# A change to a kernel

A Trainium2 kernel in raw Bass. Each change is traced through the code before it is run; then its result is given, and at the end why.

## The inputs

From the reference program:

~~~python
D_MODEL = 1024
BATCH = 1
SEQ = 1024
DEPTH = 2
CHUNK = 64
N_MIXERS = 2
POOL_WINDOWS = (2, 4, 8, 16)
N_POOL_GROUPS = len(POOL_WINDOWS)
POOL_GROUP = D_MODEL // N_POOL_GROUPS
N_HEADS = 8
HEAD_DIM = D_MODEL // N_HEADS
CONV_WIDTH = 4
D_FF = 4 * D_MODEL
RMS_EPS = 1e-6
PROJ_WIDTH = 4 * D_MODEL + 2 * N_HEADS
N_POOL_LAYERS = (DEPTH + 1) // 2
N_MLSTM_LAYERS = DEPTH // 2
kernel_name = "hybrid_pool_mlstm_sandwich_trunk"
_drawn_inputs = setup_inputs
def setup_inputs(seed: int = 0) -> dict:
    key = jax.random.key(seed)
    ks = jax.random.split(key, 20)
    nrm = jax.random.normal
    f32 = jnp.float32
    x = nrm(ks[0], (BATCH, SEQ, D_MODEL), f32)
    mix_pre_g = 1.0 + 0.02 * nrm(ks[1], (DEPTH, D_MODEL), f32)
    mix_post_g = 1.0 + 0.02 * nrm(ks[2], (DEPTH, D_MODEL), f32)
    ffn_pre_g = 1.0 + 0.02 * nrm(ks[3], (DEPTH, D_MODEL), f32)
    ffn_post_g = 1.0 + 0.02 * nrm(ks[4], (DEPTH, D_MODEL), f32)
    pool_w = nrm(ks[5], (N_POOL_LAYERS, N_POOL_GROUPS, POOL_GROUP, POOL_GROUP), f32) * POOL_GROUP ** -0.5
    pool_b = 0.02 * nrm(ks[6], (N_POOL_LAYERS, D_MODEL), f32)
    pool_scale = 1.0 + 0.1 * nrm(ks[7], (N_POOL_LAYERS, D_MODEL), f32)
    mlstm_w_in = nrm(ks[8], (N_MLSTM_LAYERS, D_MODEL, PROJ_WIDTH), f32) * D_MODEL ** -0.5
    mlstm_conv_w = nrm(ks[9], (N_MLSTM_LAYERS, CONV_WIDTH, 2 * D_MODEL), f32) * CONV_WIDTH ** -0.5
    mlstm_conv_b = 0.02 * nrm(ks[10], (N_MLSTM_LAYERS, 2 * D_MODEL), f32)
    mlstm_i_bias = 0.1 * nrm(ks[11], (N_MLSTM_LAYERS, N_HEADS), f32)
    mlstm_f_bias = (jnp.linspace(3.0, 6.0, N_HEADS, dtype=f32)[None, :]
                    + 0.1 * nrm(ks[12], (N_MLSTM_LAYERS, N_HEADS), f32))
    mlstm_head_norm_w = 1.0 + 0.02 * nrm(ks[13], (N_MLSTM_LAYERS, D_MODEL), f32)
    mlstm_w_out = nrm(ks[14], (N_MLSTM_LAYERS, D_MODEL, D_MODEL), f32) * D_MODEL ** -0.5
    mlp_w1 = nrm(ks[15], (DEPTH, D_MODEL, D_FF), f32) * D_MODEL ** -0.5
    mlp_w2 = nrm(ks[16], (DEPTH, D_FF, D_MODEL), f32) * D_FF ** -0.5
    return {"x": x, "mix_pre_g": mix_pre_g, "mix_post_g": mix_post_g,
            "ffn_pre_g": ffn_pre_g, "ffn_post_g": ffn_post_g,
            "pool_w": pool_w, "pool_b": pool_b, "pool_scale": pool_scale,
            "mlstm_w_in": mlstm_w_in, "mlstm_conv_w": mlstm_conv_w, "mlstm_conv_b": mlstm_conv_b,
            "mlstm_i_bias": mlstm_i_bias, "mlstm_f_bias": mlstm_f_bias,
            "mlstm_head_norm_w": mlstm_head_norm_w, "mlstm_w_out": mlstm_w_out,
            "mlp_w1": mlp_w1, "mlp_w2": mlp_w2}
def setup_inputs(seed=0):
    import zlib
    import numpy as np
    out = dict(_drawn_inputs(seed))
    spreads = {}
    factors = {'mix_post_g': 2.89,
     'ffn_pre_g': 9.132,
     'ffn_post_g': 8.855,
     'mlstm_conv_b': 8.0,
     'mlstm_i_bias': 64.0,
     'mlstm_head_norm_w': 26.815}
    for name, (base, spread) in spreads.items():
        noise = np.random.default_rng([zlib.crc32(name.encode()), seed]).standard_normal(out[name].shape)
        drawn = base * np.exp(spread * noise) if base else spread * noise
        out[name] = __import__('jax').numpy.asarray(drawn.astype(out[name].dtype))
    for name, factor in factors.items():
        out[name] = (out[name] * factor).astype(out[name].dtype)
    return out
~~~

## The kernel

This version passes the check below. Parts that the changes do not touch are left out, as marked.

~~~python
from contextlib import ExitStack
import numpy as np
import concourse.bass as bass
from concourse import mybir
ALU = mybir.AluOpType
ACT = mybir.ActivationFunctionType
F32 = mybir.dt.float32
F32R = mybir.dt.float32r
RADD = bass.bass_isa.ReduceOp.add
P = 128
D = 1024
SEQ = 1024
HALVES = 2
# ... lines 14 to 16 left out
HEADS = 8
# ... lines 18 to 28 left out
FT = 4
# ... lines 30 to 34 left out
PLAIN = 6
PAIRS = (F_TILES - PLAIN) // 2
# ... lines 37 to 46 left out
STEPS = HALVES * HEADS
# ... lines 48 to 83 left out
def heads_out(j):
    return j // FT - 1 if j > FT and j % FT == 1 else None
# ... lines 86 to 93 left out
def plan():
# ... lines 95 to 122 left out
        for half in range(HALVES):
# ... lines 124 to 127 left out
    def mlp(layer):
        for s in range(FRONT):
            part, f = s // PLAIN, s % PLAIN
            key = ("second", layer, 0, f) if part == 1 else ("first", layer, part // 2, f)
# ... lines 132 to 155 left out
    for j in range(STEPS):
# ... lines 157 to 162 left out
        for t in range(HEAD_BLOCKS):
            u = block(("head", j, t), D_HEAD + (j % HEADS) * HEAD_BLOCKS + t)
            group(("head", j, t), "act")
            ends(u)
    project_out(STEPS // FT - 1)
# ... lines 168 to 186 left out
def build(nc, x_in, x_tokens, weights, w_first, w_second, vecs_in, consts_in, bands_in, out):
    plan_ = plan()
    BLOCK, DRAM, GROUPS, EVAC, COUNT = (
# ... lines 190 to 195 left out
    with ExitStack() as ctx:
# ... lines 197 to 224 left out
        with ExitStack() as arena:
# ... lines 226 to 238 left out
            with ExitStack() as first:
                x_first = first.enter_context(nc.sbuf_tensor("x_first", [P, KT, T], F32))
# ... lines 241 to 244 left out
            hid_hi = sb1("hid_hi", [P, FT, T], F32R)
            hid_lo = sb1("hid_lo", [P, FT, T], F32R)
# ... lines 247 to 267 left out
            m_run = sb1("m_run", [HEADS, STEPS])
# ... lines 269 to 391 left out
        stored = {w: sem(f"x_stored_{w}") for w in ("first", "chain")}
# ... lines 393 to 446 left out
        def window_bank(half, k):
            if half == 0:
                return core[k % 3]
            return (core[0], core[1], core[2], bank[0], bank[1], bank[2], core[0], core[1])[k]
        def evacuated(eng, key):
            who, count = EVAC[GROUPS[key]]
            eng.wait_ge(evac_s[who], count)
        def block_row(n):
            return ROW[UNIT[n]] * T
        def plain_bank(layer, m):
            q = (POOL_GROUPS if layer == 0 else POOL_GROUPS + LSTM_GROUPS) + m
            return bank[q % BANKS]
        def plain_of_bank(layer, b, half):
            return max(m for m in range((half + 1) * PLAIN) if plain_bank(layer, m) is bank[b])
        def second_bank(d):
            return eight[(d + 4) % KT]
        def pair_banks(i):
            return bank[0:3] if i % 2 else core[0:3]
        SUM_ORDER = ("P4", "P6", "P7", "P5")
        SUM_OF = {"P6": "P6", "P7": "P7", "P5": "P4", "P3": "P5"}
        HELD = {"P1": A11, "P2": A12, "P4": A22, "P6": A11, "P7": A22, "P5": A21, "P3": A12}
        def sum_count(layer, kind, i):
            return (layer * len(SUM_ORDER) + SUM_ORDER.index(kind)) * PAIRS + i + 1
        def second_weight(n):
            kind, i = step_of(n)
            if n < AHEAD:
                return raw[:, n * T:(n + 1) * T]
            return w2[HELD[kind]][:, i, :]
        def bank_complete(eng, layer, kind, at, of):
            products = list(SECOND_ORDER)
            before = layer * (2 * (KT - 1) + NP * 3)
            if kind != "N0":
                before += KT - 1 + 3 * (NP if kind == "N1" else products.index(kind))
            if at < of - 1:
                eng.wait_ge(bank_done, before + at + 1)
            elif kind == "N0":
                eng.wait_ge(group_done, PLAIN_DONE[layer, 2 * PLAIN - 1])
            else:
                n = STEPS2 - 1 if kind == "N1" else (products.index(kind) + 1) * PAIRS - 1
                eng.wait_ge(group_done, STEP[layer, n][1])
        CHAIN_RUNS = (1, 2, 3, 4, 5, 6)
        CHAIN_SUMS = {1: 0, 2: 1, 3: 3, 4: 5, 5: 7, 6: 9}
        P7_AT, P5_AT, P3_AT, N1_AT = (SECOND_ORDER.index("P7") * PAIRS, SECOND_ORDER.index("P5") * PAIRS,
                                      SECOND_ORDER.index("P3") * PAIRS, NP * PAIRS)
        FIRST_SLOTS = {
            "root_post": {1: 1}, "recip_post": {1: 1},
            "residual": {2: (0, 1), 3: (2, 3), 4: (4, 5), 5: (6, 7)},
            "square": {2: (0,), 3: (1, 2), 4: (3, 4), 5: (5,), 6: (6, 7)},
            "add": {3: (0, 1), 4: (2, 3), 5: (4,), 6: (5, 6), 7: (7,)},
            "root_pre": {8: 1}, "recip_pre": {8: 1},
            "normed": {8: (0, 1, 2), 9: (3, 4, 5), 10: (6, 7)},
# ... lines 498 to 504 stand in the diff
                "post_add": {b + 1: (0, 1), b + 2: (2, 3), b + 3: (4, 5), b + 4: (6, 7)},
                "root_post": {b + 6: 1}, "recip_post": {b + 7: 1},
                "residual": {b + 8 + i: ks for i, ks in enumerate(SIX)},
                "square": {b + 9 + i: ks for i, ks in enumerate(SIX)},
                "add": {b + 10 + i: ks for i, ks in enumerate(SIX)},
                "root_pre": {b + 17: 1}, "recip_pre": {b + 18: 1},
                "normed": {b + 19 + i: (2 * i, 2 * i + 1) for i in range(4)},
                "high": {b + 20 + i: (2 * i, 2 * i + 1) for i in range(4)},
                "low": {b + 21 + i: (2 * i, 2 * i + 1) for i in range(4)},
            }
        LSTM_SLOTS = {3: lstm_slots(5), 4: lstm_slots(HEAD_BLOCKS * (HEADS + 1) + 1)}
        RESIDUAL_AT = (P3_AT - 1, P3_AT + 3, P3_AT + 4, P3_AT + 6, P3_AT + 7, P3_AT + 9, P3_AT + 10, P3_AT + 11)
        SECOND_SLOTS = {
            "post_square": {P7_AT + 2: (0,), P7_AT + 3: (1,), P7_AT + 4: (2,), P7_AT + 5: (3,),
                            P5_AT + 4: (4,), P5_AT + 5: (5,), P5_AT + 6: (6,), P5_AT + 7: (7,)},
            "post_add": {P7_AT + 3: (0,), P7_AT + 4: (1,), P7_AT + 5: (2,), P7_AT + 6: (3,),
                         P5_AT + 5: (4,), P5_AT + 6: (5,), P5_AT + 7: (6,), P5_AT + 8: (7,)},
            "root_post": {P3_AT - 2: 1}, "recip_post": {P3_AT - 2: 1},
            "residual": {at: (k,) for k, at in enumerate(RESIDUAL_AT)},
            "square": {at + 1: (k,) for k, at in enumerate(RESIDUAL_AT)},
            "add": {at + 2: (k,) for k, at in enumerate(RESIDUAL_AT)},
            "root_pre": {N1_AT + 1: 1}, "recip_pre": {N1_AT + 1: 1},
            "normed": {N1_AT + 1: (0, 1), N1_AT + 2: (2, 3), N1_AT + 3: (4, 5), N1_AT + 4: (6, 7)},
            "high": {N1_AT + 2: (0, 1), N1_AT + 3: (2, 3), N1_AT + 4: (4, 5), N1_AT + 5: (6, 7)},
            "low": {N1_AT + 3: (0, 1), N1_AT + 4: (2, 3), N1_AT + 5: (4, 5, 6, 7)},
        }
        @block.sync
        def _(sp):
            def split_done(u):
                sp.wait_ge(hi_ready, u + 1)
                sp.wait_ge(lo_ready, u + 1)
            def load(n):
                if n >= RAW:
                    split_done(UNIT[n - RAW])
                sp.dma_start(raw[:, (n % RAW) * BLK:(n % RAW + 1) * BLK], weights[DRAM[n]]).then_inc(raw_landed[n % RAW], 16)
            def loads(first, end):
                for n in range(first, end):
                    load(n)
            def pair_load(layer, i):
                if i == 1:
                    split_done(UNIT[BLOCK["first", layer, 1, PLAIN - 1]])
                elif i >= 2:
                    split_done(PAIR[layer, i - 2, "P4"][0])
                else:
                    sp.wait_ge(hn_ready, CHAIN["pool" if layer == 0 else "lstm", 1] + 1)
                sp.dma_start(pair_raw(i)[:, :], w_first[layer, i]).then_inc(pair_landed[i % 2], 16)
            def pair_store(layer, i):
                n = layer * PAIRS + i
                sp.wait_ge(h_sums, 4 * (n + 1))
                sp.dma_start(h_pair_dram[i], y[i % 2][:, 0:NP, :]).then_inc(pair_stored[i % 2], 16)
# ... lines 555 to 568 left out
            def mlp(layer):
                b0 = BLOCK["first", layer, 0, 0]
# ... lines 571 to 615 left out
            loads(BLOCK["gate", 0], BLOCK["first", 1, 0, 0])
# ... lines 617 to 628 left out
        def _(pe):
# ... lines 630 to 662 left out
            def window_tile(half, k):
# ... lines 664 to 668 left out
                elif half and k < 6:
                    bank_free(GROUPS["pool", 1, k - 3])
# ... lines 671 to 684 left out
            def pool_group(half, d):
                b, w = d // 4, d // 2
                split_ready(BLOCK["pool", b])
                g = GROUPS["pool", half, d]
# ... lines 689 to 693 left out
            def second_product(n0, g0, tile0):
                split_ready(n0)
                for ks in (range(FT - 1), [FT - 1]):
                    for d in range(2):
                        if ks[0] == 0:
                            bank_free(g0 + d)
                        o = bank[(g0 + d) % BANKS][:, :]
                        for k in ks:
                            if d == 0:
                                pe.wait_ge(hid_ready, tile0 + k + 1)
                            c = block_row(n0) + k * 2 * P + d * P
# ... lines 705 to 707 left out
                            last = nc.tensor.matmul(o, b, hid_hi[:, k, :], start=False, stop=(k == FT - 1))
                        if k == FT - 1:
                            last.then_inc(group_done, 1)
                for b in range(1, OUT_BLOCKS):
                    split_ready(n0 + b)
                    for d in range(2):
                        g = g0 + 2 * b + d
                        bank_free(g)
                        three_passes(g, block_row(n0 + b), lambda k: k * 2 * P + d * P,
                                     lambda k: hid_hi[:, k, :], lambda k: hid_lo[:, k, :], range(FT))
            def plain_first(layer, half):
# ... lines 719 to 721 left out
                for f in range(PLAIN):
                    n = BLOCK["first", layer, half, f]
# ... lines 724 to 828 left out
            def second(layer):
                for n in range(STEPS2):
# ... lines 831 to 837 left out
                    first, last = k == 0, k == (PLAIN if plain else PAIRS) - 1
# ... lines 839 to 842 left out
                    for d in ds:
                        if first:
# ... lines 845 to 848 left out
                        nc.tensor.matmul(o[:, :], a, hh, start=(fresh and first), stop=False, skip_group_check=True)
# ... lines 850 to 855 left out
            def out_piece(g, d, ks):
                n = BLOCK["out", g, d // 2]
                o = bank[GROUPS["out", g, d] % BANKS][:, :]
                if ks[0] == 0:
                    split_ready(n)
                    bank_free(GROUPS["out", g, d])
                for k in ks:
                    if d == 0:
                        pe.wait_ge(hid_ready, FT * g + k + 1)
# ... lines 865 to 868 left out
                    last = nc.tensor.matmul(o, b, hid_hi[:, k, :], start=False, stop=(k == FT - 1))
                if ks[-1] == FT - 1:
                    last.then_inc(group_done, 1)
            def last_head(j, g):
# ... lines 873 to 885 left out
                for d in range(4, KT):
                    out_piece(g, d, range(FT))
            def project(key, n, half):
                split_ready(n)
                bank_free(GROUPS[key])
                three_passes(GROUPS[key], block_row(n), lambda k: k * P,
# ... lines 892 to 899 left out
            def turn(j):
                pe.wait_ge(qk_ready, 2 * (j + 1))
                evacuated(pe, ("head", j, 2))
# ... lines 903 to 944 left out
            def lstm():
                pe.wait_ge(vecs_in_s, 32)
                for j in range(STEPS):
                    half = j // HEADS
                    g = heads_out(j)
                    if g is not None:
                        second_product(BLOCK["out", g, 0], GROUPS["out", g, 0], FT * g)
# ... lines 952 to 956 left out
                    for t, work in enumerate((turn, updates, numerators, turn_back)):
# ... lines 958 to 961 left out
                        project(("head", j, t), BLOCK["head", j, t], half)
# ... lines 963 to 966 left out
                last_head(STEPS - 1, STEPS // FT - 1)
# ... lines 968 to 1016 left out
        def xnew_store(eng, chain, k):
# ... lines 1018 to 1021 left out
            else:
                eng.dma_start(x_scratch[half, k], y[half][:, k, :]).then_inc(stored["chain" if chain else "first"], 16)
# ... lines 1024 to 1061 left out
        def _(act):
            steps = OwnSteps(act, act_own)
            def split_hi(n):
                if n >= NB:
                    return
                act.wait_ge(raw_landed[n % RAW], 16 * (n // RAW + 1))
                u = UNIT[n]
                if BEFORE[u]:
                    act.wait_ge(group_done, BEFORE[u])
                nc.scalar.copy(w_hi[:, ROW[u] * T:(ROW[u] + 2) * T],
                               raw[:, (n % RAW) * BLK:(n % RAW + 1) * BLK]).then_inc(hi_ready, 1)
# ... lines 1073 to 1160 left out
            def plain(layer):
                b0 = BLOCK["first", layer, 0, 0]
                for s in range(FRONT):
                    if s == 2 * PLAIN:
                        part_out(layer, range(BANKS))
                    if s + 1 < FRONT:
                        if s or not layer:
                            split_hi(b0 + s + 1)
# ... lines 1169 to 1234 left out
            def second_hi(layer, n):
                kind, i = step_of(n)
                u, _ = STEP[layer, n]
                if kind == "N1":
                    split_hi(BLOCK["second", layer, 1, i])
# ... lines 1240 to 1257 left out
            def second(layer):
# ... lines 1259 to 1264 left out
                split_hi(BLOCK["second", layer, 1, PLAIN - 1] + 1)
# ... lines 1266 to 1281 left out
                act.dma_start(row_scratch[half, 1], rows[64:64 + HEADS, :]).then_inc(rows_stored, 16)
            def tick(j, part):
                at = HEAD_BLOCKS * j + part
                chain_slot(3 if j < HEADS else 4, LSTM_SLOTS[3 if j < HEADS else 4], at)
            def out_copy(g, k):
                n = GROUPS["out", g, k]
                act.wait_ge(group_done, COUNT[n])
                nc.scalar.copy(y[g // 2][:, k, :], bank[n % BANKS][:, :]).then_inc(evac_s["act"], 1)
            def value_copy(j):
                act.wait_ge(group_done, COUNT[GROUPS["head", j, 2]])
                if j:
                    act.wait_ge(turned, j)
                nc.scalar.copy(vT[:, :], bank[GROUPS["head", j, 2] % BANKS][:, :]).then_inc(evac_s["act"], 1)
            def output_gate(j):
                act.wait_ge(group_done, COUNT[GROUPS["head", j, 3]])
                if j >= 2:
                    act.wait_ge(gated_ready, j - 1)
                nc.scalar.activation(oT[:, j % 2, :], bank[GROUPS["head", j, 3] % BANKS][:, :],
                                     ACT.Tanh, scale=0.5).then_inc(evac_s["act"], 1)
            def query(j):
                act.wait_ge(conv_ready, 2 * j + 1)
                if j >= 2:
                    act.wait_ge(qs_ready, j - 1)
                    act.wait_ge(turned, j - 1)
                nc.scalar.activation(qT[:, j % 2, :], win[:, 0, HALO:], ACT.Silu).then_inc(qk_ready, 1)
            def keys(j):
                act.wait_ge(conv_ready, 2 * j + 2)
                nc.scalar.activation(kT[:, :], win[:, 1, HALO:], ACT.Silu).then_inc(qk_ready, 1)
            def first_head():
                split_hi(BLOCK["gate", 0] + 1)
                split_hi(BLOCK["head", 0, 0] + 1)
                gates(0)
                split_hi(BLOCK["head", 0, 1] + 1)
                conv_input(0, 0)
                conv_input(0, 1)
                split_hi(BLOCK["head", 0, 2] + 1)
                value_copy(0)
                split_hi(BLOCK["head", 0, 3] + 1)
                gate_weights(0)
                output_gate(0)
                query(0)
                keys(0)
                tick(0, 2)
            def lstm():
                first_head()
                for j in range(1, STEPS + 1):
                    half = j // HEADS
                    g = heads_out(j)
                    if g is not None:
                        for b in range(OUT_BLOCKS):
                            split_hi(BLOCK["out", g, b] + 1)
# ... lines 1333 to 1338 stand in the diff
                        by_tokens(j - 1)
                        split_hi(BLOCK["out", STEPS // FT - 1, 1])
                        steps.finish(nc.scalar.activation(ssq[:, 1, 0:1], eps[:, :], ACT.Sqrt))
                        head_norm(j - 1)
                        continue
                    if j % HEADS == 0:
                        split_hi(BLOCK["gate", half] + 1)
                    split_hi(BLOCK["head", j, 0] + 1)
                    if j % HEADS == 0:
                        gates(half)
                    if j % HEADS == 1:
                        act.wait_ge(rows_stored, 32 * (half + 1))
                        rows_to_all(j - 1)
                    tick(j - 1, 3)
                    split_hi(BLOCK["head", j, 1] + 1)
# ... lines 1354 to 1371 stand in the diff
                g = STEPS // FT - 1
                for b in range(1, OUT_BLOCKS):
                    split_hi(BLOCK["out", g, b] + 1)
                for k in range(KT - 2):
                    post_square(5, k)
                split_hi(BLOCK["first", 1, 0, 1])
                for k in range(KT - 2, KT):
                    post_square(5, k)
            def conv_input(j, t):
                act.wait_ge(group_done, COUNT[GROUPS["head", j, t]])
                o = bank[GROUPS["head", j, t] % BANKS]
                tile, i = t * HEADS + j % HEADS, TAPS - 1
                if j:
                    act.wait_ge(conv_ready, 2 * j - 1 + t)
                    act.wait_ge(qk_ready, 2 * j - 1 + t)
                nc.scalar.activation(win[:, t, HALO:], o[:, :], ACT.Identity,
                                     bias=vecs[:, V_CONV_B + tile:V_CONV_B + tile + 1],
                                     scale=vecs[:, V_CONV_W + i * 2 * HEADS + tile:V_CONV_W + i * 2 * HEADS + tile + 1])
                nc.scalar.copy(craw[:, t, HALO:], o[:, :]).then_inc(evac_s["act"], 1)
            def rows_to_all(j):
                if j >= 2:
                    act.wait_ge(prob_ready, j - 1)
                    act.wait_ge(state_ready, j - 1)
                    act.wait_ge(qs_ready, j - 1)
                for r, dst in enumerate((mx_b, inter_b)):
                    act.dma_start(dst[:, j % 2, :],
                                  row_scratch[j // HEADS, r, j % HEADS:j % HEADS + 1, :].to_broadcast([P, T])
                                  ).then_inc(bcast_landed[j % 2], 16)
            def decay_matrix(j):
                h, head = j // HEADS, j % HEADS
                act.wait_ge(mm_ready, j + 1)
                act.wait_ge(gate_cols_ready, h + 1)
                for c in range(CPH):
                    s = slice(c * LC, (c + 1) * LC)
                    last = nc.scalar.activation(mx_b[:, j % 2, s], mx_b[:, j % 2, s], ACT.Exp,
                                                bias=cols[:, h, c, head:head + 1])
                last.then_inc(decays, 1)
            def by_tokens(j):
                h, head = j // HEADS, j % HEADS
                act.wait_ge(gate_cols_ready, h + 1)
                act.wait_ge(turned, j + 1)
                if j:
                    act.wait_ge(num_done, j)
                for c in range(CPH):
                    s = slice(c * LC, (c + 1) * LC)
                    last = nc.scalar.activation(kw[:, s], core[0][:, s], ACT.Copy,
                                                scale=cols[:, h, c, 32 + head:33 + head])
                last.then_inc(kw_ready, 1)
                nc.scalar.copy(v_tok[:, :, 0:HEAD_DIM],
                               core[1][:, :].rearrange("p (c d) -> p c d", c=CPH)).then_inc(vtok_ready, 1)
            def head_squares(j):
# ... lines 1423 to 1460 left out
            def pool_out(half, k):
                g = GROUPS["pool", half, k]
# ... lines 1463 to 1474 left out
            for b in range(POOL_BLOCKS):
                split_hi(b)
# ... lines 1477 to 1483 left out
            for k in range(KT):
                pool_out(0, k)
                act.wait_ge(evac_s["act"], EVAC[GROUPS["pool", 0, k]][1])
# ... lines 1487 to 1497 left out
            split_hi(POOL_BLOCKS)
# ... lines 1499 to 1509 left out
                second(layer)
                if layer == 0:
                    lstm()
            for at, k in enumerate(LAST_D):
                act.wait_ge(y_added, ADDS + ADD_END["P3"] + at + 1)
                square(NORMS - 1, k)
            root(norms.pop(0))
            for at, k in enumerate(k for k in range(KT) if k not in END_ADDED):
                act.wait_ge(end_done, at + 1)
                nc.scalar.copy(end_sq[:, k, :], last_bank(k)[:, :]).then_inc(end_taken, 1)
        @block.vector
        def _(dve):
            steps = OwnSteps(dve, dve_own)
            norms = [0, 1, 13]
            def split_lo(n):
                if n >= NB:
                    return
                u = UNIT[n]
                dve.wait_ge(hi_ready, u + 1)
                s = slice(ROW[u] * T, (ROW[u] + 2) * T)
                dve.tensor_tensor(w_lo[:, s], raw[:, (n % RAW) * BLK:(n % RAW + 1) * BLK],
                                  w_hi[:, s].bitcast(F32), ALU.subtract).then_inc(lo_ready, 1)
            def reciprocal_root(n):
                dve.wait_ge(std_ready, n + 1)
                dve.reciprocal(rstd[:, :], tot[:, :]).then_inc(rstd_ready, 1)
            def token_bands(half):
                dve.wait_ge(tok_std, half + 1)
                dve.wait_ge(bands_in_s, 16)
                s = slice(half * CPH, (half + 1) * CPH)
                steps.finish(dve.reciprocal(rs[:, s], ssq[:, 1, s]))
                if half:
                    dve.wait_ge(windows_done, KT)
                for c in range(CPH):
                    i = half * CPH + c
                    r = rs[:, i:i + 1]
                    ins = dve.tensor_scalar(band[c], band_consts[:, 0:B_FIRST], r, None, ALU.mult)
                    if i == 0:
                        steps.finish(ins)
                        ins = dve.tensor_scalar(
                            band[c].rearrange("p (w n) -> p w n", w=NW)[:, :, 0:HALO],
                            band_consts[:, B_FIRST:BANDS].rearrange("p (w n) -> p w n", w=NW),
                            r, None, ALU.mult)
                    if i == CPH - 1:
                        dve.tensor_scalar(halo_band.rearrange("p (w n) -> p w n", w=NW),
                                          band_consts[:, 0:B_FIRST].rearrange("p (w n) -> p w n", w=NW)[:, :, P:SPAN],
                                          r, None, ALU.mult).then_inc(halo_ready, 1)
                    ins.then_inc(bands_ready, 1)
            def pooled_low(half, k):
                at = KT * half + k
                dve.wait_ge(pooled_hi, at + 1)
                dve.scalar_tensor_tensor(out=XL(half, k), in0=window_bank(half, k)[:, :],
# ... lines 1561 to 1567 stand in the diff
                    for d in range(2):
                        k = 2 * b + d
                        g = g0 + k
                        if first:
                            continue
                        dve.wait_ge(group_done, COUNT[g])
# ... lines 1574 to 1579 stand in the diff
                    return
                if k > 1:
                    dve.wait_ge(chain_sum, 7 * m + k - 1)
                dve.tensor_tensor(acc[:, :], sq[:, 0, :] if k == 1 else acc[:, :], sq[:, k % 2, :],
                                  ALU.add).then_inc(chain_sum, 1)
                if k == KT - 1:
                    dve.wait_ge(chain_sum, 7 * (m + 1))
                    dve.sem_inc(acc_ready, 1)
            def chain_residual(chain, k):
                (_, half), post, _, _ = CHAINS[chain]
                at = KT * chain + k
                steps.finish(normed(dve, step_t[:, :], y[half][:, k, :], post + k))
                dve.wait_ge(xold_landed[at % 2], 16 * ((at - KT) // 2 + 1))
                dve.tensor_tensor(y[half][:, k, :], xold[:, at % 2, :], step_t[:, :], ALU.add).then_inc(xnew_ready, 1)
                dve.wait_ge(xnew_ready, at + 1)
                dve.sem_inc(xold_used, 1)
            def chain_normed(chain, k):
                (_, half), _, pre, _ = CHAINS[chain]
                at = KT * CHAIN_RUNS.index(chain) + k
                normed(dve, y[half][:, k, :], y[half][:, k, :], pre + k).then_inc(chain_hn, 1)
            def chain_low(chain, k):
                (_, half), _, _, _ = CHAINS[chain]
                at = KT * CHAIN_RUNS.index(chain) + k
                dve.wait_ge(chain_hi, at + 1)
                dve.wait_ge(chain_hn, at + 1)
                dve.tensor_tensor(XL(half, k), y[half][:, k, :], XH(half, k).bitcast(F32),
                                  ALU.subtract).then_inc(chain_lo, 1)
                if k == KT - 1:
                    dve.wait_ge(chain_lo, at + 1)
                    dve.sem_inc(hn_ready, 1)
            def chain_slot(chain, slots, at):
                _, _, pre, _ = CHAINS[chain]
                m = CHAIN_SUMS[chain]
                for k in slots.get("post_add", {}).get(at, ()):
                    chain_total(k, m)
                if at in slots["recip_post"]:
                    reciprocal_root(NORM_POST[chain])
                    dve.wait_ge(rstd_ready, NORM_POST[chain] + 1)
                if pre is not None:
                    for k in slots["add"].get(at, ()):
                        chain_total(k, m + (chain != 1))
                for k in slots["residual"].get(at, ()):
                    chain_residual(chain, k)
                if pre is None:
                    return
                if at in slots["recip_pre"]:
                    reciprocal_root(NORM_PRE[chain])
                    dve.wait_ge(rstd_ready, NORM_PRE[chain] + 1)
                    dve.wait_ge(stored["chain"], 16 * KT * chain)
                for k in slots["low"].get(at, ()):
                    chain_low(chain, k)
# ... lines 1631 to 1680 left out
            def plain(layer):
                b0 = BLOCK["first", layer, 0, 0]
                for s in range(FRONT):
                    if s + 1 < FRONT:
                        if s or not layer:
                            split_lo(b0 + s + 1)
# ... lines 1687 to 1777 left out
            def second_lo(layer, n):
                kind, i = step_of(n)
                u, _ = STEP[layer, n]
                if kind == "N1":
                    split_lo(BLOCK["second", layer, 1, i])
# ... lines 1783 to 1814 left out
            def second(layer):
# ... lines 1816 to 1825 left out
                split_lo(BLOCK["second", layer, 1, PLAIN - 1] + 1)
                second_add(layer, STEPS2 - 1)
            def gates(half):
                t = [y[half][0:HEADS, i, :] for i in range(8)]
                g = GROUPS["gate", half]
# ... lines 1831 to 1839 left out
            def gate_chain(half, between):
                t = [y[half][0:HEADS, i, :] for i in range(8)]
                dve.wait_ge(gate_l, half + 1)
                steps.finish(dve.scalar_tensor_tensor(out=t[4], in0=t[1], scalar=0.0, in1=t[4],
                                                      op0=ALU.min, op1=ALU.subtract))
                for c in range(CPH):
                    s = slice(c * LC, (c + 1) * LC)
                    ins = dve.tensor_tensor_scan(t[2][:, s], zrow[:, :], t[4][:, s], 0.0, ALU.add, ALU.add)
                steps.finish(ins)
                steps.finish(dve.tensor_tensor(t[0], t[0], t[2], ALU.subtract))
                between()
                for c in range(CPH):
                    s = slice(c * LC, (c + 1) * LC)
                    e = (c + 1) * LC
                    i = half * CPH + c
                    steps.finish(dve.tensor_tensor_scan(t[3][:, s], zrow[:, :], t[0][:, s], m_run[:, i:i + 1],
                                                        ALU.add, ALU.max))
                    steps.finish(dve.tensor_tensor(m_run[:, i + 1:i + 2], t[3][:, e - 1:e], t[2][:, e - 1:e], ALU.add))
                    dve.tensor_scalar(t[5][:, s], t[3][:, s], -1.0, m_run[:, i:i + 1], ALU.mult, ALU.add)
                    ins = dve.tensor_scalar(t[6][:, s], t[0][:, s], t[3][:, e - 1:e], None, ALU.subtract)
                steps.finish(ins)
                dve.tensor_tensor(t[7], t[2], t[3], ALU.add).then_inc(gate_args, 1)
# ... lines 1862 to 1870 left out
            def conv(j, t):
                tile = t * HEADS + j % HEADS
                src = craw[:, t, :]
                dve.wait_ge(evac_s["act"], EVAC[GROUPS["head", j, t]][1])
                steps.finish(dve.tensor_copy(src[:, 0:HALO], taps[:, tile, :]))
                dve.tensor_copy(taps[:, tile, :], src[:, T:T + HALO])
                dst = win[:, t, HALO:]
                for i in range(TAPS - 1):
                    lag = TAPS - 1 - i
                    w = vecs[:, V_CONV_W + i * 2 * HEADS + tile:V_CONV_W + i * 2 * HEADS + tile + 1]
                    ins = dve.scalar_tensor_tensor(out=dst, in0=src[:, HALO - lag:HALO + T - lag], scalar=w, in1=dst,
                                                   op0=ALU.mult, op1=ALU.add)
                    if i < TAPS - 2:
                        steps.finish(ins)
                ins.then_inc(conv_ready, 1)
# ... lines 1886 to 1906 left out
            def denominators(j):
                h, head = j // HEADS, j % HEADS
# ... lines 1909 to 1917 left out
                steps.finish(dve.tensor_tensor(small[:, 3, :], small[:, 2, :], cols[:, h, :, 96 + head], ALU.max))
# ... lines 1919 to 1923 left out
                steps.finish(dve.reciprocal(small[:, 7, :], small[:, 6, :]))
                steps.finish(dve.tensor_tensor(small[:, 7, :], small[:, 7, :], small[:, 4, :], ALU.mult))
                for c in range(CPH):
                    o = (c % 2) * (HEAD_DIM + 1)
                    ins = dve.tensor_scalar(hnorm[:, c * LC:(c + 1) * LC], core[2 + c // 2][:, o:o + HEAD_DIM],
                                            small[:, 7, c:c + 1], None, ALU.mult)
                ins.then_inc(hnorm_ready, 1)
            def gate_head(j):
                k = j % HEADS
                dve.wait_ge(hT_done, j + 1)
                dve.wait_ge(evac_s["act"], EVAC[GROUPS["head", j, 3]][1])
                w = half_norm[:, k:k + 1]
                steps.finish(dve.scalar_tensor_tensor(out=relu_sq[:, :], in0=oT[:, j % 2, :], scalar=1.0,
                                                      in1=core[0][:, :], op0=ALU.add, op1=ALU.mult))
                dve.sem_inc(gated_ready, 1)
                steps.finish(dve.tensor_scalar(hid_hi[:, j % FT, :], relu_sq[:, :], w, None, ALU.mult))
                dve.scalar_tensor_tensor(out=hid_lo[:, j % FT, :], in0=relu_sq[:, :], scalar=w,
                                         in1=hid_hi[:, j % FT, :].bitcast(F32),
                                         op0=ALU.mult, op1=ALU.subtract).then_inc(hid_ready, 1)
            def rows_for(j):
                dve.wait_ge(bcast_landed[j % 2], 32 * (j // 2 + 1))
                dve.tensor_tensor(mx_b[:, j % 2, :], mask, mx_b[:, j % 2, :], ALU.subtract).then_inc(mm_ready, 1)
                dve.wait_ge(qk_ready, 2 * j + 1)
                if j:
                    dve.wait_ge(num_done, j)
                dve.tensor_tensor(qs[:, :], qT[:, j % 2, :], inter_b[:, j % 2, :], ALU.mult).then_inc(qs_ready, 1)
            def tick(j, part):
                at = HEAD_BLOCKS * j + part
                chain_slot(3 if j < HEADS else 4, LSTM_SLOTS[3 if j < HEADS else 4], at)
            def first_head():
                split_lo(BLOCK["gate", 0] + 1)
                gates(0)
                split_lo(BLOCK["head", 0, 0] + 1)
                split_lo(BLOCK["head", 0, 1] + 1)
                gate_chain(0, lambda: split_lo(BLOCK["head", 0, 2] + 1))
                split_lo(BLOCK["head", 0, 3] + 1)
                conv(0, 0)
                conv(0, 1)
                gate_tail(0)
                tick(0, 2)
            def lstm():
                dve.wait_ge(group_done, STEP[0, STEPS2 - 1][1])
                dve.memset(taps[:, :, :], 0.0)
                dve.memset(zrow[:, :], 0.0)
                dve.memset(m_run[:, 0:1], 0.0)
                dve.memset(rows[:, :], 0.0)
                dve.tensor_scalar(half_norm[:, :], vecs[:, V_HEAD_NORM:V_HEAD_NORM + HEADS], 0.5, None, ALU.mult)
                dve.memset(state[:, :, :], 0.0)
                steps.finish(dve.memset(v_tok[:, :, HEAD_DIM:], 1.0))
                first_head()
                for j in range(1, STEPS + 1):
# ... lines 1975 to 1981 stand in the diff
                        split_lo(BLOCK["out", STEPS // FT - 1, 1])
                        states(j - 1)
                        denominators(j - 1)
                        normalize(j - 1)
                        gate_head(j - 1)
                        continue
                    if j % HEADS == 0:
                        split_lo(BLOCK["gate", half] + 1)
# ... lines 1990 to 2014 stand in the diff
                g = STEPS // FT - 1
                take_out(g // 2, BLOCK["out", g, 0], GROUPS["out", g, 0], g % 2 == 0)
                for k in range(KT - 3):
                    chain_total(k, CHAIN_SUMS[5])
                split_lo(BLOCK["first", 1, 0, 1])
                for k in range(KT - 3, KT):
                    chain_total(k, CHAIN_SUMS[5])
            dve.wait_ge(vecs_in_s, 32)
            dve.tensor_tensor(pool_bs[:, :], vecs[:, V_POOL_B:V_POOL_B + KT], vecs[:, V_POOL_S:V_POOL_S + KT],
                              ALU.mult).then_inc(bs_ready, 1)
            token_bands(0)
            for b in range(POOL_BLOCKS):
                split_lo(b)
            for k in range(KT):
                pooled_low(0, k)
            token_bands(1)
            for k in range(1, KT):
                dve.wait_ge(sq_ready, k + 1)
                if k > 1:
                    dve.wait_ge(sq_added, k - 1)
                dve.tensor_tensor(squares[k], squares[k - 1], squares[k], ALU.add).then_inc(sq_added, 1)
            pooled_low(1, 0)
            reciprocal_root(norms.pop(0))
            def low(k):
                for at in RESIDUAL_LOW.get(k, ()):
                    pooled_low(1, at)
            add_residual(dve, steps, low)
            split_lo(POOL_BLOCKS)
            reciprocal_root(norms.pop(0))
            dve.wait_ge(rstd_ready, 2)
            dve.wait_ge(stored["first"], 16 * KT)
            for k in range(KT + 1):
                if k < KT:
                    normed(dve, y[0][:, k, :], y[0][:, k, :], V_FFN_PRE + k).then_inc(hn0_part, 1)
                if k:
                    dve.wait_ge(hn0_hi, k)
                    dve.wait_ge(hn0_part, k)
                    dve.tensor_tensor(XL(0, k - 1), y[0][:, k - 1, :],
                                      XH(0, k - 1).bitcast(F32), ALU.subtract).then_inc(hn0_tiles, 1)
                    dve.wait_ge(hn0_tiles, k)
            dve.sem_inc(hn_ready, 1)
            for layer in range(2):
                plain(layer)
                pairs_first(layer)
                second(layer)
                if layer == 0:
                    lstm()
            base = KT * FOREGROUND.index(NORMS - 1)
            dve.wait_ge(sq_ready, base + 6)
            dve.tensor_tensor(end_sq[:, 1, :], end_sq[:, 0, :], end_sq[:, 1, :], ALU.add).then_inc(end_sums, 1)
            dve.wait_ge(sq_ready, base + 8)
# ... lines 2066 to 2078 left out
def kernel(x, mix_pre_g, mix_post_g, ffn_pre_g, ffn_post_g, pool_w, pool_b, pool_scale,
# ... lines 2080 to 2088 left out
    def first_pairs(w1):
        tiles = tiles_of(w1[:, PLAIN * P:], KT, P).reshape(PAIRS, 2, P, 2, FT * P)
        return tiles.transpose(0, 2, 1, 3, 4).reshape(PAIRS, P, 4 * FT * P)
# ... lines 2092 to 2102 left out
    outs = [tiles_of(w_out[0][g * FT * P:(g + 1) * FT * P], FT, 2 * P) for g in range(2)]
# ... lines 2104 to 2116 left out
    def averages(w, to, first=False):
        lag = to[None, :] - at[:, None]
        mean = np.where((lag >= 0) & (lag < w), 1.0, 0.0) / (np.minimum(to + 1, w) if first else w)
# ... lines 2120 to 2136 left out
~~~

## The check

Each version is built for the chip and then run in the instruction-level simulator with its race detector on. The run must end, and the outputs must be finite and agree with the reference within bounds. A version can fail by a data race, a semaphore race, a deadlock, NaN or inf, wrong values, a read of memory that it has not written, or a refusal by the build. The simulator fills memory that was never written with NaN and refuses most reads of bytes that still belong to an earlier tile. The race detector takes semaphore waits and drains, with what follows from them, as order. Queue order serves between TensorE's matmuls and transposes, except in the row-tile case below; on another engine it does not order a compute instruction's write after an earlier compute instruction's read, whatever the distance. It also counts as data races, when nothing orders them, two engines on one PSUM bank and 32-partition quadrant, reads included; two matmuls from different row tiles of one tiling mode into one bank and quadrant; and two Pool instructions in which different Q7 cores both read or both write the same 16 partitions, the cores being counted from each operand's start partition. A wait on an engine's compute instruction covers its earlier compute instructions. Most reads of SBUF or PSUM bytes last written under another tensor's name are refused, padding included.

## Change 1, to the kernel above

~~~diff
--- before.py
+++ after.py
@@ -498,7 +498,7 @@
             "high": {9: (0, 1, 2), 10: (3, 4, 5), 11: (6, 7)},
             "low": {9: (0, 1), 10: (2, 3, 4), 11: (5, 6, 7)},
         }
-        SIX = ((0,), (1,), (2, 3), (4,), (5, 6), (7,))
+        SIX = ((0,), (1, 2), (3, 4), (5,), (6,), (7,))
         def lstm_slots(b):
             return {
                 "post_square": {b: (0, 1), b + 1: (2, 3), b + 2: (4, 5), b + 3: (6, 7)},
@@ -1333,6 +1333,8 @@
                             if g % 2 == 0:
                                 for d in range(2):
                                     out_copy(g, 2 * b + d)
+                            if b == 1 and j < STEPS:
+                                tick(j - 1, 2)
                     if j == STEPS:
                         tick(j - 1, 3)
                         decay_matrix(j - 1)
@@ -1354,18 +1356,19 @@
                     conv_input(j, 0)
                     by_tokens(j - 1)
                     decay_matrix(j - 1)
+                    conv_input(j, 1)
                     tick(j, 0)
+                    split_hi(BLOCK["head", j, 2] + 1)
                     query(j)
                     if j % HEADS:
                         rows_to_all(j)
                     tick(j, 1)
-                    split_hi(BLOCK["head", j, 2] + 1)
-                    conv_input(j, 1)
                     value_copy(j)
                     head_norm(j - 1)
                     split_hi(BLOCK["head", j, 3] + 1)
                     keys(j)
-                    tick(j, 2)
+                    if j % FT:
+                        tick(j, 2)
                     output_gate(j)
                     if j % HEADS == 0:
                         gate_weights(half)
@@ -1561,7 +1564,7 @@
                                          scalar=vecs[:, V_MIX_PRE + k:V_MIX_PRE + k + 1],
                                          in1=XH(half, k).bitcast(F32),
                                          op0=ALU.mult, op1=ALU.subtract).then_inc(pooled_ready, 1)
-            def take_out(half, n0, g0, first):
+            def take_out(half, n0, g0, first, between=None):
                 for b in range(OUT_BLOCKS):
                     if b or n0 != BLOCK["out", STEPS // FT - 1, 0]:
                         split_lo(n0 + b + 1)
@@ -1574,6 +1577,8 @@
                         dve.wait_ge(evac_s["act"], EVAC[GROUPS["out", 2 * half, k]][1])
                         dve.tensor_tensor(y[half][:, k, :], bank[g % BANKS][:, :], y[half][:, k, :],
                                           ALU.add).then_inc(evac_s["dve"], 1)
+                    if b == 1 and between:
+                        between()
             def chain_total(k, m):
                 dve.wait_ge(chain_sq, KT * m + k + 1)
                 if k == 0:
@@ -1975,7 +1980,7 @@
                     half = j // HEADS
                     g = heads_out(j)
                     if g is not None:
-                        take_out(g // 2, BLOCK["out", g, 0], GROUPS["out", g, 0], g % 2 == 0)
+                        take_out(g // 2, BLOCK["out", g, 0], GROUPS["out", g, 0], g % 2 == 0, lambda: tick(j - 1, 2))
                     if j == STEPS:
                         tick(j - 1, 3)
                         probabilities(j - 1)
@@ -1990,25 +1995,27 @@
                         gates(half)
                     split_lo(BLOCK["head", j, 0] + 1)
                     tick(j - 1, 3)
-                    split_lo(BLOCK["head", j, 1] + 1)
+                    if j % HEADS == 0:
+                        gate_chain(half, lambda: split_lo(BLOCK["head", j, 1] + 1))
+                    else:
+                        split_lo(BLOCK["head", j, 1] + 1)
                     conv(j, 0)
                     if j % HEADS == 1:
                         gate_columns(half)
                         rows_for(j - 1)
                     probabilities(j - 1)
                     tick(j, 0)
-                    if j % HEADS == 0:
-                        gate_chain(half, lambda: None)
                     states(j - 1)
+                    conv(j, 1)
+                    split_lo(BLOCK["head", j, 2] + 1)
                     tick(j, 1)
-                    split_lo(BLOCK["head", j, 2] + 1)
-                    conv(j, 1)
                     denominators(j - 1)
                     normalize(j - 1)
                     split_lo(BLOCK["head", j, 3] + 1)
                     if j % HEADS:
                         rows_for(j)
-                    tick(j, 2)
+                    if j % FT:
+                        tick(j, 2)
                     gate_head(j - 1)
                     if j % HEADS == 0:
                         gate_tail(half)
~~~

### Trace

1. The diff, hunk by hunk.
 - `SIX` regroups k = 0..7 for the `residual`, `square` and `add` slots of `lstm_slots`. It touches `sq`, `acc`, `y` and semaphores `chain_sq`, `chain_sum`, `xnew_ready`.
 - ACT `lstm`: after out block b == 1, `tick(j - 1, 2)` is called when `heads_out(j)` is not None.
 - ACT loop body: `conv_input(j, 1)` and `split_hi(BLOCK["head", j, 2] + 1)` move earlier; `tick(j, 2)` is skipped when j % FT == 0.
 - DVE `take_out`: new `between` callback after b == 1, passed as `tick(j - 1, 2)`.
 - DVE loop body: `gate_chain` moves before `conv(j, 0)` with `split_lo` of head block 1 inside it; `conv(j, 1)` and the split of block 2 move before `tick(j, 1)`; `tick(j, 2)` is skipped when j % FT == 0.

2. Tick bookkeeping. `heads_out(j)` is not None for `j > FT and j % FT == 1`, so j = 5, 9, 13. There `tick(4, 2)`, `tick(8, 2)`, `tick(12, 2)` run. The skipped calls are at j = 4, 8, 12; j = 16 leaves by `continue` before that line. Each slot is still run once. `tick(4, 3)` comes later in iteration 5 on both engines, so slot 18 precedes slot 19. The lambda is called inside the same iteration, so its j is current. This part closes.

3. Slot numbers. `at = HEAD_BLOCKS * j + part`, with four parts (turn, updates, numerators, turn_back), so HEAD_BLOCKS is 4. For chain 3, `lstm_slots(5)`: residual slots 13..18, `square` slots 14..19 (`b + 9 + i`), `add` slots 15..20 (`b + 10 + i`).
 New `square`: 14:(0), 15:(1,2), 16:(3,4), 17:(5), 18:(6), 19:(7).
 New `add`: 15:(0), 16:(1,2), 17:(3,4), 18:(5), 19:(6), 20:(7).
 Before the change, `square` was 14:(0), 15:(1), 16:(2,3), 17:(4), 18:(5,6), 19:(7), and `add` one slot later.

4. Buffer use. `chain_total` reads `sq[:, 0, :] if k == 1 else acc[:, :]` and `sq[:, k % 2, :]`. For k == 0 it returns without reading. So `sq` tile 0, holding the square of k = 0, is first read by the sum of k = 1, and the square of k = 2 goes into the same tile 0. Square 2 therefore may not be written until sum 1 is done. Sum 1 raises `chain_sum` to 7m + 1.

 The ACT body that writes the squares is left out. Does the printed code give that order by another route? In the version before, square 2 was in ACT slot 16 and sum 1 in DVE slot 16. On ACT, `by_tokens(3)` and `decay_matrix(3)` come before `tick(4, 0)`. Their waits on `mm_ready` and `kw`-side semaphores concern DVE work issued before DVE's `tick(4, 0)`, such as `rows_for(3)`. Nothing there follows sum 1. A race-free earlier version thus needs a wait on the sum in front of square 2, on `chain_sum` or something after it. The other tables fit this: in `FIRST_SLOTS` square (1, 2) and add (0, 1) share slot 3, and `post_square` (2, 3) and `post_add` (0, 1) share slot b + 1.

5. Does the new grouping keep sum 1 in a slot that DVE can reach? Square 2 is now in slot 15, and sum 1 in slot 16. Slot 15 is 4*3 + 3, hence `tick(3, 3)`, called in iteration j = 4. Slot 16 is `tick(4, 0)`, in iteration 4 too, further down.
 ACT, j = 4: `split_hi(BLOCK["head", 4, 0] + 1)`; `tick(3, 3)`; `split_hi(BLOCK["head", 4, 1] + 1)`; `conv_input(4, 0)`.
 DVE, j = 4: `split_lo(BLOCK["head", 4, 0] + 1)`; `tick(3, 3)`; `split_lo(BLOCK["head", 4, 1] + 1)`; `conv(4, 0)`; `probabilities(3)`; `tick(4, 0)`.
 In `tick(3, 3)` ACT writes square 1, then holds at square 2 until sum 1 is done.
 DVE in its slot 15 runs `chain_total(0)`, which returns, and the residuals of that slot, (3, 4). These depend on loads and on earlier products.
 DVE then meets `split_lo`, whose line is `dve.wait_ge(hi_ready, u + 1)`. That count comes from the `split_hi` that ACT places after `tick(3, 3)`. Even without it, `conv(4, 0)` waits `evac_s["act"]` at the count of head (4, 0), produced by `conv_input(4, 0)`, also behind ACT's blocked tick.
 So DVE cannot reach `tick(4, 0)` and ACT cannot leave `tick(3, 3)`. The Trainium skill's PSUM page says the ScalarE and VectorE queues are strict FIFO, so neither engine can pass its blocked instruction. The cycle is closed.

6. The remaining squares of chain 3. Square 3 needs tile 1 free, sum 1, slot 16: same slot. Square 4 (slot 16) needs sum 2, slot 16. Square 5 (17) needs sum 3 (17). Square 6 (18) needs sum 4 (17). Square 7 (19) needs sum 5 (18). Only square 2 crosses a slot. In chain 4 (b = 37) square 2 is in slot 47, `tick(11, 3)`, and sum 1 in slot 48, `tick(12, 0)`: the same cycle would recur.

7. Could the ACT wait be looser, so that square 2 goes ahead? Then tile 0 would be overwritten while sum 1, issued later on DVE, has still to read it: wrong data. Step 4 shows the earlier version needed the wait, so this variant is the less likely one.

8. `conv_input(j, 1)` moved before `tick(j, 0)`. It waits `group_done` of head (j, 1); that block's split was issued in an earlier `split_hi`. Evacuation order on ACT stays head 0, 1, 2, 3, so `EVAC` counts hold. Its guards `conv_ready` 2j and `qk_ready` 2j come from iteration j - 1. `conv(j, 1)` on DVE still follows `conv(j, 0)`, so `conv_ready` order holds, and `query(j)` waits 2j + 1. Whether PE `updates` blocks ahead of head (j, 1) rests on lines left out.

9. `gate_chain(half, ...)` at j = 8 waits `gate_l` of half 1. ACT's `gates(half)` precedes `tick(7, 3)`; the line that raises `gate_l` is left out. This is after step 5 in time and does not affect the verdict.

10. Weighing. The first fault met is in iteration 4: ACT's square 2 in slot 15 waits for DVE's sum 1 in slot 16, and DVE's way to slot 16 goes through ACT work placed after slot 15. It does not depend on timing. The wrong data of step 7 ranks second, only if the unseen wait is absent. The forecast is a deadlock.

Verdict before the run: it deadlocks (chance of passing: 4 in 100).

### Result

The version deadlocked.

~~~text
DeadlockException: Deadlock detected!
simulate(): machine quiescent with 12 timeline(s) still parked — deadlock:
  Core 0: DVE waits for ACT, ACT waits for DVE.
  Core 0: DVE is stuck at I-18209 (TensorTensor, kernel.py:1533): w_hi_ready (Sem132) is 227 and must be >= 228. ACT I-13679 (TensorCopy, kernel.py:1071) would add 1, but comes 2 instructions after I-13676, where ACT is stuck; 268 more instructions would add to it.
  Core 0: ACT is stuck at I-13676 (Activation, kernel.py:1099): chain_square_summed (Sem202) is 28 and must be >= 29. DVE I-18224 (TensorTensor, kernel.py:1588) would add 1, but comes 8 instructions after I-18209, where DVE is stuck; 41 more instructions would add to it.
  Core 0: PL is stuck at I-11608 (DMACopy, kernel.py:1023): xnew_ready (Sem148) is 29 and must be >= 30. DVE I-18231 (TensorTensor, kernel.py:1598) would add 1, b
~~~

## Trying a fix

Step 5 found this: ACT's `chain_square_summed` 29 is 7 * 4 + 1, chain 3's sum 1; DVE's `w_hi_ready` 228 is the split behind ACT's tick. A repair must place squares 1 and 2 in different slots; moving `k` = 1 earlier keeps the later groups.

~~~diff
--- before.py
+++ after.py
@@ -499,5 +499,5 @@
             "low": {9: (0, 1), 10: (2, 3, 4), 11: (5, 6, 7)},
         }
-        SIX = ((0,), (1, 2), (3, 4), (5,), (6,), (7,))
+        SIX = ((0, 1), (2,), (3, 4), (5,), (6,), (7,))
         def lstm_slots(b):
             return {
~~~

Square 1 moves to slot 14 and sum 1 to slot 15, beside square 2; DVE reaches that slot without ACT work placed behind it. Square 4 and sum 2 share slot 16, and later squares have their sums in time. Chain 4 follows the same offsets. The risk is the first residual slot, which now needs two `xold` tiles, and the moved `gate_chain` and convolutions, which rest partly on left-out lines. A pass is the likelier end. Chance of passing: 77 in 100.

The patched version passed the check.

The pass confirms that the new `SIX` removes the cycle in both chains; the patched version was not run on a chip. It cures the fault and adds no wait. It gives up the `(1, 2)` group: k = 1 joins k = 0, a slot earlier. "A repair must place squares 1 and 2 in different slots" holds for an edit to `SIX` alone, whose groups `add` takes one slot after `square`, but it is too strong for a repair in general: `FIRST_SLOTS` puts both in slot 3, where sum 1 stands too. The moved calls are not proven singly.

## Why change 1 failed

The rule comes from the code and its semaphores: a square may not overwrite its `sq` tile before the sum that reads it, so that sum has to lie in a slot which DVE can reach without ACT work issued after the square. The old `SIX` kept this with `(1,), (2, 3)`: square 2 shared a slot with sum 1.

A chip would hang too: the Trainium skill's PSUM page gives both engines strict FIFO queues, and each waits on work queued behind the other's block.

The trace in hindsight. Step 5 decided it, naming the pair, which the message bears out, and the iteration and the two slots, which follow from the printed tables; the slot arithmetic of steps 3 and 6 holds.

Step 4 has one inexact phrase, "waits on `mm_ready` and `kw`-side semaphores": `by_tokens` only increments `kw_ready`; it waits on `gate_cols_ready`, `turned` and `num_done`. The lines that raise these three are left out, so it is not shown that they all concern DVE work. The conclusion does not depend on it.

Step 4's wait was inferred, since the squares' body is left out; the message shows it. That also settles step 7: the variant without the wait does not exist. The open doubts of steps 8 and 9, about PE order and the moved `gate_chain`, are settled in the simulator, because the patched version keeps both moves and passes. The recurrence in chain 4, slots 47 and 48, was not reached by the failing run; its arithmetic recounts.

To carry over. When a slot table shared by two engines is regrouped, compare, for each reused buffer, the slot of the new write with the slot of the read that frees it, and check that the reader can reach that slot without work the writer issues after its own.
